# Rescheduling the operand sums of the seven-product (Winograd-style) FFN down projection, and re-homing the buffer for its first sum

A Trainium2 kernel in Tile, reviewed for correctness before it was run.

## The reference

~~~python
import jax, jax.numpy as jnp
from jax import lax
import numpy as np
D_MODEL = 1024
BATCH = 1
SEQ = 512
DEPTH = 1
EPS = 1e-6
NEG_INF = -1e30
FORCE_SCORE = 1e4
N_BRANCH = 3
GMLP_WIDTH = 1024
GMLP_GROUPS = 4
GMLP_GROUP_DIM = GMLP_WIDTH // GMLP_GROUPS
GMLP_CHUNK = 128
NSA_HEADS = 16
NSA_KV_GROUPS = 4
NSA_HEAD_DIM = 64
NSA_HPG = NSA_HEADS // NSA_KV_GROUPS
NSA_Q_WIDTH = NSA_HEADS * NSA_HEAD_DIM
NSA_KV_WIDTH = NSA_KV_GROUPS * NSA_HEAD_DIM
CMP_BLOCK = 32
CMP_STRIDE = 16
CMP_HIDDEN = 256
SEL_BLOCK = 64
SEL_TOP_N = 16
WINDOW = 512
NSA_Q_CHUNK = 64
RNN_WIDTH = 1024
RNN_HEADS = 16
RNN_HEAD_DIM = RNN_WIDTH // RNN_HEADS
CONV_WIDTH = 4
LRU_C = 8.0
D_FF = -(-8 * D_MODEL // (3 * 256)) * 256
IN_SPLITS = (GMLP_WIDTH, GMLP_WIDTH, NSA_Q_WIDTH, 6 * NSA_KV_WIDTH, N_BRANCH * NSA_HEADS, RNN_WIDTH, RNN_WIDTH, N_BRANCH * D_MODEL)
D_IN = sum(IN_SPLITS)
kernel_name = "hybrid_gmlp_nsa_rglru_block"
def rms_norm(x, g):
    xf = x.astype(jnp.float32)
    y = xf * lax.rsqrt(jnp.mean(xf * xf, axis=-1, keepdims=True) + EPS)
    return (y * g.astype(jnp.float32)).astype(x.dtype)
def layer_norm(x, g, b):
    xf = x.astype(jnp.float32)
    mu = jnp.mean(xf, axis=-1, keepdims=True)
    var = jnp.mean(jnp.square(xf - mu), axis=-1, keepdims=True)
    y = (xf - mu) * lax.rsqrt(var + EPS) * g.astype(jnp.float32) + b.astype(jnp.float32)
    return y.astype(x.dtype)
def gmlp_mixer(u, v, ln_g, ln_b, w_s, b_s):
    B, S, _ = u.shape
    n_chunks = S // GMLP_CHUNK
    vn = layer_norm(v, ln_g, ln_b).reshape(B, n_chunks, GMLP_CHUNK, GMLP_GROUPS, GMLP_GROUP_DIM)
    causal = jnp.tril(jnp.ones((GMLP_CHUNK, GMLP_CHUNK), w_s.dtype))
    w = w_s * causal
    mixed = jnp.einsum('gts,bnsgd->bntgd', w, vn) + b_s.T[None, None, :, :, None]
    return u * mixed.reshape(B, S, GMLP_WIDTH)
def nsa_mixer(q, k_cmp, v_cmp, k_slc, v_slc, k_win, v_win, branch_gates,
              pe_k, pe_v, wk1, wk2, wv1, wv2):
    B, S, _ = q.shape
    G, HP, DH = NSA_KV_GROUPS, NSA_HPG, NSA_HEAD_DIM
    scale = DH ** -0.5
    qh = q.reshape(B, S, G, HP, DH).transpose(0, 2, 3, 1, 4)
    def kv_heads(t):
        return t.reshape(B, S, G, DH).transpose(0, 2, 1, 3)
    k_cmp, v_cmp, k_slc, v_slc, k_win, v_win = map(kv_heads, (k_cmp, v_cmp, k_slc, v_slc, k_win, v_win))
    pos = jnp.arange(S)
    n_cmp = (S - CMP_BLOCK) // CMP_STRIDE + 1
    blk_idx = jnp.arange(n_cmp)[:, None] * CMP_STRIDE + jnp.arange(CMP_BLOCK)[None, :]
    def compress(t, pe, w1, w2):
        blocks = t[:, :, blk_idx] + pe
        flat = blocks.reshape(B, G, n_cmp, CMP_BLOCK * DH)
        return jax.nn.gelu(flat @ w1) @ w2
    kc = compress(k_cmp, pe_k, wk1, wk2)
    vc = compress(v_cmp, pe_v, wv1, wv2)
    cmp_end = jnp.arange(n_cmp) * CMP_STRIDE + CMP_BLOCK - 1
    valid_c = cmp_end[None, :] <= pos[:, None]
    s_c = jnp.einsum('bghsd,bgnd->bghsn', qh, kc).astype(jnp.float32) * scale
    s_c = jnp.where(valid_c, s_c, NEG_INF)
    p_c = jax.nn.softmax(s_c, axis=-1) * jnp.any(valid_c, axis=-1)[:, None].astype(jnp.float32)
    o_cmp = jnp.einsum('bghsn,bgnd->bghsd', p_c.astype(vc.dtype), vc)
    n_sel = S // SEL_BLOCK
    c_start = np.arange(n_cmp) * CMP_STRIDE
    s_start = np.arange(n_sel) * SEL_BLOCK
    overlap = np.clip(np.minimum(c_start[:, None] + CMP_BLOCK, s_start[None, :] + SEL_BLOCK)
                      - np.maximum(c_start[:, None], s_start[None, :]), 0, None) / CMP_BLOCK
    overlap = jnp.asarray(overlap, jnp.float32)
    imp = jnp.einsum('bghsn,nj->bgsj', p_c, overlap)
    cur = (pos // SEL_BLOCK)[:, None]
    j = jnp.arange(n_sel)[None, :]
    forced = (j == 0) | (j == cur) | (j == cur - 1)
    imp = jnp.where(forced, FORCE_SCORE, jnp.where(j > cur, NEG_INF, imp))
    top_n = min(SEL_TOP_N, n_sel)
    _, sel_idx = lax.top_k(imp, top_n)
    k_sb = k_slc.reshape(B, G, n_sel, SEL_BLOCK, DH)
    v_sb = v_slc.reshape(B, G, n_sel, SEL_BLOCK, DH)
    pad = jnp.zeros((B, G, WINDOW, DH), k_win.dtype)
    k_wp = jnp.concatenate([pad, k_win], axis=2)
    v_wp = jnp.concatenate([pad, v_win], axis=2)
    gather = jax.vmap(jax.vmap(lambda blocks, ix: blocks[ix]))
    C = NSA_Q_CHUNK
    n_chunks = S // C
    q_ch = jnp.moveaxis(qh.reshape(B, G, HP, n_chunks, C, DH), 3, 0)
    idx_ch = jnp.moveaxis(sel_idx.reshape(B, G, n_chunks, C, top_n), 2, 0)
    def chunk_fn(args):
        c, qc, ic = args
        t = c * C + jnp.arange(C)
        kg = gather(k_sb, ic)
        vg = gather(v_sb, ic)
        kpos = ic[..., None] * SEL_BLOCK + jnp.arange(SEL_BLOCK)
        s = jnp.einsum('bghcd,bgckld->bghckl', qc, kg).astype(jnp.float32) * scale
        s = jnp.where((kpos <= t[:, None, None])[:, :, None], s, NEG_INF)
        p = jax.nn.softmax(s.reshape(B, G, HP, C, top_n * SEL_BLOCK), axis=-1).reshape(s.shape)
        o_s = jnp.einsum('bghckl,bgckld->bghcd', p.astype(vg.dtype), vg)
        kw = lax.dynamic_slice_in_dim(k_wp, c * C, WINDOW + C, axis=2)
        vw = lax.dynamic_slice_in_dim(v_wp, c * C, WINDOW + C, axis=2)
        wpos = c * C - WINDOW + jnp.arange(WINDOW + C)
        wmask = (wpos[None, :] >= 0) & (wpos[None, :] <= t[:, None]) & (wpos[None, :] > t[:, None] - WINDOW)
        sw = jnp.einsum('bghcd,bgkd->bghck', qc, kw).astype(jnp.float32) * scale
        sw = jnp.where(wmask, sw, NEG_INF)
        o_w = jnp.einsum('bghck,bgkd->bghcd', jax.nn.softmax(sw, axis=-1).astype(vw.dtype), vw)
        return o_s, o_w
    o_slc, o_win = lax.map(chunk_fn, (jnp.arange(n_chunks), q_ch, idx_ch))
    o_slc = jnp.moveaxis(o_slc, 0, 3).reshape(B, G, HP, S, DH)
    o_win = jnp.moveaxis(o_win, 0, 3).reshape(B, G, HP, S, DH)
    g = jax.nn.sigmoid(branch_gates).reshape(B, S, G, HP, N_BRANCH).transpose(0, 2, 3, 1, 4)
    o = g[..., 0:1] * o_cmp + g[..., 1:2] * o_slc + g[..., 2:3] * o_win
    return o.transpose(0, 3, 1, 2, 4).reshape(B, S, NSA_Q_WIDTH)
def rglru_mixer(xr, gate, conv_w, conv_b, w_a, b_a, w_x, b_x, lam):
    B, S, _ = xr.shape
    xc = lax.conv_general_dilated(xr, conv_w[:, None, :], window_strides=(1,),
                                  padding=[(CONV_WIDTH - 1, 0)],
                                  dimension_numbers=('NWC', 'WIO', 'NWC'),
                                  feature_group_count=RNN_WIDTH) + conv_b
    xh = xc.reshape(B, S, RNN_HEADS, RNN_HEAD_DIM)
    r = jax.nn.sigmoid(jnp.einsum('bshi,hio->bsho', xh, w_a).reshape(B, S, RNN_WIDTH) + b_a)
    i = jax.nn.sigmoid(jnp.einsum('bshi,hio->bsho', xh, w_x).reshape(B, S, RNN_WIDTH) + b_x)
    log_a = -LRU_C * r.astype(jnp.float32) * jax.nn.softplus(-lam.astype(jnp.float32))
    a = jnp.exp(log_a)
    b_in = jnp.sqrt(-jnp.expm1(2.0 * log_a)) * (i * xc).astype(jnp.float32)
    def combine(left, right):
        a1, b1 = left
        a2, b2 = right
        return a2 * a1, a2 * b1 + b2
    _, h = lax.associative_scan(combine, (a, b_in), axis=1)
    return h.astype(xr.dtype) * jax.nn.gelu(gate)
def hybrid_layer(x, g_pre_mix, g_post_mix, g_pre_ffn, g_post_ffn, w_in,
                 gmlp_ln_g, gmlp_ln_b, gmlp_ws, gmlp_bs,
                 nsa_pe_k, nsa_pe_v, nsa_wk1, nsa_wk2, nsa_wv1, nsa_wv2,
                 rnn_conv_w, rnn_conv_b, rnn_wa, rnn_ba, rnn_wx, rnn_bx, rnn_lam,
                 w_br_a, w_br_b, w_br_c, w_o, w_ffn_in, w_ffn_out):
    B, S, _ = x.shape
    h = rms_norm(x, g_pre_mix)
    z = h @ w_in
    split_points = [int(p) for p in np.cumsum(IN_SPLITS)[:-1]]
    u, v, q, kv, nsa_g, xr, rg, mg = jnp.split(z, split_points, axis=-1)
    k_cmp, v_cmp, k_slc, v_slc, k_win, v_win = jnp.split(kv, 6, axis=-1)
    y_a = gmlp_mixer(jax.nn.gelu(u), jax.nn.gelu(v), gmlp_ln_g, gmlp_ln_b, gmlp_ws, gmlp_bs)
    y_b = nsa_mixer(q, k_cmp, v_cmp, k_slc, v_slc, k_win, v_win, nsa_g,
                    nsa_pe_k, nsa_pe_v, nsa_wk1, nsa_wk2, nsa_wv1, nsa_wv2)
    y_c = rglru_mixer(xr, rg, rnn_conv_w, rnn_conv_b, rnn_wa, rnn_ba, rnn_wx, rnn_bx, rnn_lam)
    gates = jax.nn.sigmoid(mg).reshape(B, S, N_BRANCH, D_MODEL)
    merged = (gates[:, :, 0] * (y_a @ w_br_a)
              + gates[:, :, 1] * (y_b @ w_br_b)
              + gates[:, :, 2] * (y_c @ w_br_c))
    x = x + rms_norm(merged @ w_o, g_post_mix)
    hf = rms_norm(x, g_pre_ffn)
    f_gate, f_up = jnp.split(hf @ w_ffn_in, 2, axis=-1)
    f = (jax.nn.silu(f_gate) * f_up) @ w_ffn_out
    return x + rms_norm(f, g_post_ffn)
def setup_inputs(seed: int = 0) -> dict:
    key = jax.random.key(seed)
    keys = iter(jax.random.split(key, 48))
    L = DEPTH
    def nrm(shape, scale):
        return jax.random.normal(next(keys), shape, jnp.float32) * scale
    def gain(n):
        return 1.0 + nrm((L, n), 0.05)
    u_lam = jax.random.uniform(next(keys), (L, RNN_WIDTH), jnp.float32, minval=0.9, maxval=0.999)
    a0 = u_lam ** (1.0 / LRU_C)
    rnn_lam = jnp.log(a0) - jnp.log1p(-a0)
    return {
        "x": nrm((BATCH, SEQ, D_MODEL), 1.0),
        "g_pre_mix": gain(D_MODEL),
        "g_post_mix": gain(D_MODEL),
        "g_pre_ffn": gain(D_MODEL),
        "g_post_ffn": gain(D_MODEL),
        "w_in": nrm((L, D_MODEL, D_IN), D_MODEL ** -0.5),
        "gmlp_ln_g": gain(GMLP_WIDTH),
        "gmlp_ln_b": nrm((L, GMLP_WIDTH), 0.05),
        "gmlp_ws": nrm((L, GMLP_GROUPS, GMLP_CHUNK, GMLP_CHUNK), GMLP_CHUNK ** -0.5),
        "gmlp_bs": 1.0 + nrm((L, GMLP_GROUPS, GMLP_CHUNK), 0.1),
        "nsa_pe_k": nrm((L, CMP_BLOCK, NSA_HEAD_DIM), 0.1),
        "nsa_pe_v": nrm((L, CMP_BLOCK, NSA_HEAD_DIM), 0.1),
        "nsa_wk1": nrm((L, CMP_BLOCK * NSA_HEAD_DIM, CMP_HIDDEN), (CMP_BLOCK * NSA_HEAD_DIM) ** -0.5),
        "nsa_wk2": nrm((L, CMP_HIDDEN, NSA_HEAD_DIM), CMP_HIDDEN ** -0.5),
        "nsa_wv1": nrm((L, CMP_BLOCK * NSA_HEAD_DIM, CMP_HIDDEN), (CMP_BLOCK * NSA_HEAD_DIM) ** -0.5),
        "nsa_wv2": nrm((L, CMP_HIDDEN, NSA_HEAD_DIM), CMP_HIDDEN ** -0.5),
        "rnn_conv_w": nrm((L, CONV_WIDTH, RNN_WIDTH), CONV_WIDTH ** -0.5),
        "rnn_conv_b": nrm((L, RNN_WIDTH), 0.05),
        "rnn_wa": nrm((L, RNN_HEADS, RNN_HEAD_DIM, RNN_HEAD_DIM), RNN_HEAD_DIM ** -0.5),
        "rnn_ba": nrm((L, RNN_WIDTH), 0.1),
        "rnn_wx": nrm((L, RNN_HEADS, RNN_HEAD_DIM, RNN_HEAD_DIM), RNN_HEAD_DIM ** -0.5),
        "rnn_bx": nrm((L, RNN_WIDTH), 0.1),
        "rnn_lam": rnn_lam,
        "w_br_a": nrm((L, GMLP_WIDTH, D_MODEL), GMLP_WIDTH ** -0.5),
        "w_br_b": nrm((L, NSA_Q_WIDTH, D_MODEL), NSA_Q_WIDTH ** -0.5),
        "w_br_c": nrm((L, RNN_WIDTH, D_MODEL), RNN_WIDTH ** -0.5),
        "w_o": nrm((L, D_MODEL, D_MODEL), D_MODEL ** -0.5),
        "w_ffn_in": nrm((L, D_MODEL, 2 * D_FF), D_MODEL ** -0.5),
        "w_ffn_out": nrm((L, D_FF, D_MODEL), D_FF ** -0.5),
    }
def reference(x, g_pre_mix, g_post_mix, g_pre_ffn, g_post_ffn, w_in,
              gmlp_ln_g, gmlp_ln_b, gmlp_ws, gmlp_bs,
              nsa_pe_k, nsa_pe_v, nsa_wk1, nsa_wk2, nsa_wv1, nsa_wv2,
              rnn_conv_w, rnn_conv_b, rnn_wa, rnn_ba, rnn_wx, rnn_bx, rnn_lam,
              w_br_a, w_br_b, w_br_c, w_o, w_ffn_in, w_ffn_out):
    for l in range(DEPTH):
        x = hybrid_layer(x, g_pre_mix[l], g_post_mix[l], g_pre_ffn[l], g_post_ffn[l], w_in[l],
                         gmlp_ln_g[l], gmlp_ln_b[l], gmlp_ws[l], gmlp_bs[l],
                         nsa_pe_k[l], nsa_pe_v[l], nsa_wk1[l], nsa_wk2[l], nsa_wv1[l], nsa_wv2[l],
                         rnn_conv_w[l], rnn_conv_b[l], rnn_wa[l], rnn_ba[l], rnn_wx[l], rnn_bx[l], rnn_lam[l],
                         w_br_a[l], w_br_b[l], w_br_c[l], w_o[l], w_ffn_in[l], w_ffn_out[l])
    return x
_drawn_inputs = setup_inputs
def setup_inputs(seed=0):
    import zlib
    import numpy as np
    out = dict(_drawn_inputs(seed))
    spreads = {}
    factors = {'gmlp_ln_g': 2.929,
     'gmlp_ln_b': 3.15,
     'nsa_pe_k': 27.419,
     'rnn_ba': 6.715,
     'rnn_bx': 4.619,
     'nsa_pe_v': 2.864}
    for name, (base, spread) in spreads.items():
        noise = np.random.default_rng([zlib.crc32(name.encode()), seed]).standard_normal(out[name].shape)
        drawn = base * np.exp(spread * noise) if base else spread * noise
        out[name] = __import__('jax').numpy.asarray(drawn.astype(out[name].dtype))
    for name, factor in factors.items():
        out[name] = (out[name] * factor).astype(out[name].dtype)
    return out
~~~

## The kernel before

This version deadlocked:

~~~text
DeadlockException: Deadlock detected!
Tile bs_1339_9029 (needed by I-9030, InstDMACopy from kernel.py::1184) is waiting for a slot of tag 'w2' of pool 'phase2' (bufs=1); all of that tag's slots are held by fs1_1229_7547.
Tile raw_1424_9798 (needed by I-9799, InstDMACopy from kernel.py::155) is waiting for a slot of tag 'raw' of pool 'stage' (bufs=2); all of that tag's slots are held by raw_1400_9575, raw_1413_9693.
Tile fs_1410_9668 (needed by I-9669, InstActivation from kernel.py::87) is waiting for a slot of tag 'mo' of pool 'phase2' (bufs=4); all of that tag's slots are held by bs_1349_9173, bs_1350_9203, bs_1377_9365, bs_1378_9368.
If the tiles on a line above must be live at the same time, raise bufs= for their tag or give some of them another tag.
  line 1473, in kernel: with tile.TileContext(nc) as tc:
~~~

Parts that the change does not touch are left out, as marked.

~~~python
from contextlib import ExitStack, nullcontext
import concourse.bass as bass
import concourse.tile as tile
from concourse import mybir
from concourse._compat import with_exitstack
import concourse._compat as _compat
def _quiet(msg, *args, **kwargs):
    pass
_compat.warn_once_per_call_stack = _quiet
_compat.log.warn_once_per_call_stack = _quiet
try:
    import concourse.bass as _b
    _b.log.warn_once_per_call_stack = _quiet
except Exception:
    pass
F32 = mybir.dt.float32
F32R = mybir.dt.float32r
I32 = mybir.dt.int32
AF = mybir.ActivationFunctionType
OP = mybir.AluOpType
PSUM = bass.MemoryType.PSUM
S = 512
D = 1024
NK = 8
G = 4
NCMP = 31
NFF = 22
EPS = 1e-6
GELU_K = 0.044715
GELU_C = 0.7978845608028654
V_PRE, V_POST, V_PREF, V_POSTF, V_LNG, V_LNB = 0, 8, 16, 24, 32, 40
V_CW, V_CB, V_BA, V_BX, V_LAM = 48, 80, 88, 96, 104
NVEC = 112
T_XR, T_U, T_CMP, T_QKV, T_MG = 0, 16, 24, 28, 40
OUT_SHAPE = (S, D)
@with_exitstack
def hybrid_block(ctx: ExitStack, tc: tile.TileContext, A, out):
    nc = tc.nc
    V, SC, GP, PE, SY = nc.vector, nc.scalar, nc.gpsimd, nc.tensor, nc.sync
    const = ctx.enter_context(tc.tile_pool(name="const", bufs=1))
    mid = ctx.enter_context(tc.tile_pool(name="mid", bufs=1))
    stage = ctx.enter_context(tc.tile_pool(name="stage", bufs=2))
    merge = ctx.enter_context(tc.tile_pool(name="merge", bufs=1))
    wts = ctx.enter_context(tc.tile_pool(name="wts", bufs=2))
    big = ctx.enter_context(tc.tile_pool(name="big", bufs=1))
    early = tc.tile_pool(name="early", bufs=1)
    shared = early.__enter__()
    phase = [None]
    TAGS = {"h": 4, "y": 4, "m": 2}
    PHASES = ({"slab": 3, "wab": 2, "vt": 2, "xc": 1}, {"q": 2, "k": 1, "v": 1, "P": 2, "yb": 2, "mask": 1}, {"mo": 4, "x": 2, "gb": 1, "f": 1, "w2": 1})
    BANKS = [{"mm": 6, "tr": 2}, {"mm": 3, "sc": 2, "tr": 2, "o": 1}, {"mm": 6, "tr": 2}]
    psum = [None, None, None]
    def next_banks(i):
        if psum[0]:
            psum[0].__exit__(None, None, None)
        psum[0] = tc.tile_pool(name=f"psum{i}", bufs=1, space=PSUM, reuse_waits="tile")
        psum[1:] = psum[0].__enter__(), BANKS[i]
    def next_phase(i):
# ... lines 59 to 62 left out
        phase[0] = tc.tile_pool(name=f"phase{i}", bufs=1, reuse_waits="tile")
# ... lines 64 to 71 left out
    def slab(name, dt=F32, tag="slab", shape=(4, S)):
        pool, bufs = (merge if tag == "m" else big, TAGS[tag]) if tag in TAGS else phase_pool[tag]
        return pool.tile([128, *shape], dt, tag=tag, name=nm(name), bufs=bufs)
    def row(name, dt=F32, tag="row"):
        return mid.tile([128, S], dt, tag=tag, name=nm(name), bufs={"row": 6, "q32": 2, "tg": 2}[tag])
    def bank(tag):
        return psum[1].tile([128, S], F32, tag=tag, name=nm(tag), bufs=psum[2][tag])
# ... lines 79 to 108 left out
    FILL = (3, 2, 3, 8)
# ... lines 110 to 125 left out
    HEAD, LASTV = 2, 2
# ... lines 127 to 129 left out
    NQ, NP = 4, NFF // 2
    NS = 2 * NQ
    fo = {}
    for n in (1, 2, 5, 3, 6, 7, 4):
        if n in (6, 7, 4):
            wlist.append((A["w_fo"][NP + NS + (6, 7, 4).index(n)], None))
        wlist += [((n, q), None) for q in range(NQ)]
    wlist += [(A["w_fo"][i], None) for i in range(NS, NP)]
    wready = {}
    wnext = [0]
    wfirst = []
    def wload(upto):
        while wnext[0] < min(upto, wlimit[0]):
            i = wnext[0]
            ap, tag = wlist[i]
            if isinstance(ap, tuple):
                hi = wts.tile([128, 1024], F32R, tag="hi", name=nm("hi"), bufs=3)
                lo = wts.tile([128, 1024], F32R, tag="lo", name=nm("lo"), bufs=3)
                fo["prep"](*ap, hi, lo)
                wready[i] = (hi, lo)
                wnext[0] += 1
                continue
            raw = stage.tile([128, 1024], F32, tag="raw", name=nm("raw"), bufs=2)
# ... lines 153 to 157 left out
            if tag == "gate":
                hi = lo = wts.tile([128, 1024], F32R, tag="hi", name=nm("hi"), bufs=3)
# ... lines 160 to 168 left out
            else:
                hi = wts.tile([128, 1024], F32R, tag="hi", name=nm("hi"), bufs=3)
                lo = wts.tile([128, 1024], F32R, tag="lo", name=nm("lo"), bufs=3)
# ... lines 172 to 184 left out
    def passes(ps, hi, lo, xh, xl, m=128, n0=0, n1=S):
        t = 0
        for k in range(NK):
            for w, x in ((hi, xh), (hi, xl), (lo, xh)):
                res["mm"] = PE.matmul(ps[:m, n0:n1], w[:, k * 128:k * 128 + m], x[k][:, n0:n1], start=(t == 0),
                          stop=(t == 3 * NK - 1))
                t += 1
                if t % 6 == 0 and t < 3 * NK:
                    yield
    def matrix(ps, xh, xl, m=128):
# ... lines 195 to 198 left out
    def const0(shape, name):
        return phase_pool["slab"][0].tile(shape, F32, name=name, bufs=1)
# ... lines 201 to 209 left out
    warm = const.tile([128, 1], F32, name="warm")
    V.memset(warm, 0.0)
    SC.activation(warm, warm, AF.Exp)
    ident = const.tile([128, 128], F32, name="ident")
# ... lines 214 to 216 left out
    cmask = shared.tile([128, 4, 32], F32, name="cmask")
# ... lines 218 to 221 left out
    seen = const.tile([128, 1], F32, name="seen")
# ... lines 223 to 225 left out
    def rsqrt(dst, src, n, scale, eps):
        a = const.tile([128, 8], F32, tag="rs_a", name=nm("rs_a"), bufs=2)[:, :n]
        ib = const.tile([128, 8], I32, tag="rs_i", name=nm("rs_i"), bufs=2)[:, :n]
        t = const.tile([128, 8], F32, tag="rs_t", name=nm("rs_t"), bufs=2)[:, :n]
# ... lines 230 to 236 left out
    def rsqrt2(dst, src, n, under=None):
        a = const.tile([128, 8], F32, tag="rs_a", name=nm("rs_a"), bufs=2)[:, :n]
        t = const.tile([128, 8], F32, tag="rs_t", name=nm("rs_t"), bufs=2)
# ... lines 240 to 272 left out
    wload(3)
    xr = [slab("xrow", shape=(2, D)) for _ in range(2)]
    SY.dma_start(xr[0], A["x"][:, 0:2, :])
    wload(4)
# ... lines 277 to 279 left out
    ssx = const.tile([128, 4], F32, name="ssx")
    rstd = const.tile([128, 4], F32, name="rstd")
    rmul = const.tile([128, 3, 4], F32, name="rmul")
# ... lines 283 to 344 left out
    def load_wab():
        raw = slab("wabr", shape=(2, NK, 128))
        SY.dma_start(raw, A["wab"])
        hi = slab("wabh", F32R, "wab", (2, NK, 128))
# ... lines 349 to 419 left out
    def gmlp_prep():
        gw = slab("gw", tag="wab", shape=(3, S)).rearrange("p i (g t) -> p i g t", g=G)
        wsT, rwb = gm["ws"], gm["rwb"] = gw[:, 0], gw[:, 1:3]
        GP.dma_start(wsT, A["wsT"])
# ... lines 424 to 433 left out
    def v_half(f):
        if f == 0:
            gm["v"] = [slab("vt", tag="vt", shape=(2, D)) for _ in range(2)]
        b = [bank("mm") for _ in range(4)]
        def product(c, i, kk, t, hi, lo):
            k = 2 * i + kk
            x, w = ((gh, hi), (gl, hi), (gh, lo))[t]
            res["mm"] = PE.matmul(b[c], x[k][:, c * 128:(c + 1) * 128], w[:, kk * 512:kk * 512 + 512],
                                  start=(k == 0 and t == 0), stop=(k == NK - 1 and t == 2))
        for i in range(4 - LASTV):
            hi, lo = unit()
# ... lines 445 to 464 left out
    def v_norm():
        st = const0([128, 4, 2, 6], "bnst")
        ag = const.tile([128, 4, 2], F32, name="bnag")
        sd = const.tile([128, 2, 4], F32, name="bnsd")
# ... lines 469 to 483 left out
    def u_tile(j):
# ... lines 485 to 496 left out
        cb = shared.tile([128, 1, 128], F32, tag="cb", name=nm("cb"), bufs=2)
# ... lines 498 to 507 left out
    gates = shared.tile([128, 4, 64], F32, name="gates")
    kcb = shared.tile([128, G, 64], F32, name="kcb")
    vch = shared.tile([128, S], F32R, name="vch")
    vcl = shared.tile([128, S], F32R, name="vcl")
    GP.memset(kcb, 0.0)
    comp = {}
    def gate_tile():
        ps = bank("mm")
        w, _ = unit()
        for k in range(NK):
            for t, x in enumerate((hh, hl)):
                PE.matmul(ps, w[:, k * 128:k * 128 + 128], x[k], start=(k == t == 0), stop=(k == NK - 1 and t == 1))
            if k % 4 == 3:
                yield
# ... lines 522 to 532 left out
    def cmp_tile(i):
        kv, pr = divmod(i, 2)
        if i == 0:
            x = slab("xcmp", tag="xc", shape=(2, G, 8, 32))
            comp[0], comp[1] = x[:, 0], x[:, 1]
        X = comp[kv]
# ... lines 539 to 551 left out
    def compress(kv):
        w1 = [slab("w1", tag="wab", shape=(8, 256)) for _ in range(2)]
        for i in range(2):
            SC.dma_start(w1[i], A["cw1"][kv, :, 8 * i:8 * i + 8, :])
        w2 = const0([128, 2, 64], nm("cw2"))
        GP.dma_start(w2, A["cw2"][kv])
        pe = const0([128, 1, 32], nm("cpe"))
        GP.dma_start(pe[:, 0], A["cpe"][kv])
        X = [slab("x1", shape=(G, 8, 32)), comp[kv]]
# ... lines 561 to 584 left out
        if kv == 0:
            pk = bank("tr")
            for m in range(2):
                PE.matmul(pk[:64, :124], w2[:, m, :], h[:, m, :], start=(m == 0), stop=(m == 1))
            src = pk[:64, :124].rearrange("p (g n) -> p g n", g=G)
            SC.activation(kcb[0:64, :, 0:31], src, AF.Copy, scale=0.5)
            SC.activation(kcb[64:128, :, 32:63], src, AF.Copy, scale=0.5)
        else:
# ... lines 593 to 598 left out
            for g in range(G):
                for m in range(2):
                    PE.matmul(pk[:, g * 64:(g + 1) * 64], h4[m][:, g].rearrange("p j n -> p (j n)"),
                              w2[:, m, :], start=(m == 0), stop=(m == 1))
            src = pk[:, :256].rearrange("p (g d) -> p g d", g=G)
            vrow = row("vcb")
# ... lines 605 to 614 left out
    def q_tile(g, p):
        if p == 0:
            at[g] = dict(q=slab("q", F32R, "q"), q32=[None, None])
        Q = at[g]["q"]
# ... lines 619 to 629 left out
    def k_tile(g):
        K = slab("K", F32R, "k", (2, 2, S))
# ... lines 632 to 641 left out
    def v_pair(n):
        us = [unit() for _ in range(2)]
        bs = [bank("mm") for _ in range(2)]
        for c in range(4):
            q = slice(c * 128, (c + 1) * 128)
            ps = bs[c // 2][:, c % 2 * 256:c % 2 * 256 + 256]
            for k in range(NK):
                hi, lo = us[k // 4]
                ws = slice(k % 4 * 256, k % 4 * 256 + 256)
                for t, (x, w) in enumerate(((hh, hi), (hh, lo), (hl, hi))):
                    PE.matmul(ps, x[k][:, q], w[:, ws], start=(k == 0 and t == 0), stop=(k == NK - 1 and t == 2))
                if k % 4 == 3:
                    yield
            if c == 1:
                while n == 1 and 1 not in done:
                    yield
                VV = slab("V", F32R, "v", (4, 2, 2, 2, 64))
# ... lines 659 to 665 left out
    def cmp_attn(g):
# ... lines 667 to 674 left out
        P = row("pc").rearrange("p (a h n) -> p a h n", a=4, h=4)
        P3 = P.rearrange("p a h n -> p (a h) n")
        st = mid.tile([128, 2, 4, 4], F32, tag="pcst", name=nm("pcst"), bufs=2)
# ... lines 678 to 694 left out
        PT = [row("pct", F32R) for _ in range(2)]
# ... lines 696 to 707 left out
    class Unit:
# ... lines 709 to 716 left out
        def scores(self, j):
            g, a, n, brs = self.g, self.a, self.n, self.brs
            w = len(brs)
            if j == 0:
                self.T = slab("P", tag="P")
                self.st = mid.tile([128, 3, 4, w], F32, tag="ast", name=nm("ast"), bufs=3)
# ... lines 723 to 753 left out
        def values(self, br, kt):
            g, a = self.g, self.a
            if br == 0 and kt == 0:
                Unit.po[g, a] = bank("o")
            po, VV = Unit.po[g, a], at["v", g // 2]
            ph, pl = self.pt.pop((br, kt))
            for t, x in enumerate((ph, pl)):
                PE.matmul(po, VV[:, kt, g % 2, br].rearrange("p i d -> p (i d)"), x,
                          start=(br == 0 and kt == 0 and t == 0), stop=(br == 1 and kt == a and t == 1))
            if br == 1 and kt == a:
                o = Unit.po.pop((g, a)).rearrange("p (c r q) -> p c r q", c=2, r=2)
                for r in range(2):
# ... lines 766 to 769 left out
    def mask_in():
        mask[0] = slab("mask", tag="mask", shape=(S,))
        GP.memset(mask[0], 0.0)
        GP.affine_select(mask[0][:, 384:], mask[0][:, 384:], pattern=[[-1, 128]], compare_op=OP.is_ge,
                         fill=-1e30, base=0, channel_multiplier=1)
    def attention(fills):
        slot = [0]
        LAG_T, LAG_V, LAG_C, LAG_K = 3, 3, 4, 3
        def steps(g, slots):
            units = [Unit(g, 0, (0, 1)), Unit(g, 1, (0, 1))] + [Unit(g, a, (br,)) for a in range(2, 4) for br in range(2)]
            SQ = [(n, j) for n in range(len(units)) for j in range(4)]
            TQ = [(n, b) for n, u in enumerate(units) for b in u.blocks]
            VQ = list(TQ)
# ... lines 783 to 786 left out
            while SQ or TQ or VQ:
# ... lines 788 to 791 left out
                while room > 0:
                    if VQ and tslot.get(VQ[0], 1e9) + LAG_V <= t and g in cmp_done:
                        n, b = VQ.pop(0)
                        units[n].values(*b)
                        c = 0.43
                    elif TQ and sdone.get(TQ[0][0], 1e9) + LAG_T <= t and len(TQ) + 3 > len(VQ):
                        n, b = TQ.pop(0)
                        units[n].turn(*b)
# ... lines 800 to 802 left out
                        c = 0.41
                    elif SQ and ns < 2 and (SQ[0][0] < 2 or SQ[0][0] - 2 in tdone):
                        n, j = SQ.pop(0)
                        ns += 1
# ... lines 807 to 825 left out
        for g, fill in enumerate(fills):
# ... lines 827 to 830 left out
            for kind, gen in fill:
                while kind == "k" and more:
                    more = next(body, False)
                    slot[0] += 1
                    cmp_step()
                for _ in gen:
                    slot[0] += 1
                    age += 1
                    cmp_step()
                    if age > LAG_K and next(body, None) is None:
                        more = False
                        done.add(g)
# ... lines 843 to 869 left out
    def branch_part(b, j, y):
        ps = bank("mm")
        yield from matrix(ps, y["h"], y["l"])
        if "m" not in mg:
            mg["m"] = Pair("merged", tag="m")
        t = mg.pop((b, j))
# ... lines 876 to 885 left out
    def rows_in():
        gb = slab("gb", tag="gb", shape=(2, D))
        res["gb"] = gb
        SC.dma_start(gb[:, 0], bass.AP(tensor=A["grow"].tensor, offset=A["grow"].offset, ap=[[0, 128], [1, D]]))
# ... lines 890 to 892 left out
        V.tensor_scalar(gb[:, 1], gb[:, 1], -0.5, None, op0=OP.mult)
        xs = [slab("xr", tag="x", shape=(2, D)) for _ in range(2)]
        for i in range(2):
            SC.dma_start(xs[i], A["x"][:, 2 * i:2 * i + 2, :])
        res["x"] = [xs[c // 2][:, c % 2, :] for c in range(4)]
        res["ss"] = const.tile([128, 4, 4], F32, name="ss")
# ... lines 899 to 901 left out
    def wo_pass(c0):
# ... lines 903 to 906 left out
        for k in range(NK):
# ... lines 908 to 910 left out
            for c in (c0, c0 + 1):
                q = slice(c * 128, (c + 1) * 128)
                for f in range(2):
                    fs = slice(f * 512, f * 512 + 512)
                    for t, (x, w) in enumerate(((mg["h"], hi), (mg["h"], lo), (mg["l"], hi))):
                        res["mm"] = PE.matmul(b[c, f], x[k][:, q], w[:, fs], start=(k == 0 and t == 0),
                                  stop=(k == NK - 1 and t == 2))
                yield
        res["wo", c0] = b
    ff = {"h": {}, "l": {}, "r": []}
    def wo_norm(c0):
# ... lines 922 to 950 left out
        for f in range(2):
            for c in cs:
# ... lines 953 to 960 left out
                q = slice(c * 128, (c + 1) * 128)
                if c == c0 and f == 0:
                    ff["x", c0 // 2] = slab("xf", tag="m" if c0 else "f", shape=(2, 4, 256))
                t = ff["x", c0 // 2][:, f, :, (c - c0) * 128:(c - c0) * 128 + 128]
                SC.activation(t, pt.rearrange("p (k t) -> p k t", k=4), AF.Copy)
# ... lines 966 to 968 left out
                yield 1
                if c0 and (c, f) == (c0, 1):
                    yield 1
    def f_raw(j):
# ... lines 973 to 977 left out
    def ffn_out(j, pg, pu):
        s = row("silu")
        res["silu"] = SC.activation(s, pg, AF.Silu)
        V.tensor_mul(f_raw(j), s, pu)
    def f_split(i):
        t = slab("fs", F32R, "mo" if i == NP - 1 else "y", (2, 2, S))
        for j in range(2):
            ff["h"][2 * i + j], ff["l"][2 * i + j] = t[:, j, 0, :], t[:, j, 1, :]
            split(ff["r"][2 * i + j], t[:, j, 0, :], t[:, j, 1, :])
    def ffn_head(n):
# ... lines 988 to 996 left out
        for j in range(n):
            for k0 in range(0, NK, 4):
                for i in (2 * j, 2 * j + 1):
                    hi, lo = us[i]
                    for k in range(k0, k0 + 4):
                        for t, (w, x) in enumerate(((hi, res["fh"]), (hi, res["fl"]), (lo, res["fh"]))):
                            PE.matmul(bs[i][:, 256:], w[:, k * 128:k * 128 + 128], x[k][:, 256:], start=(k == t == 0),
                                      stop=(k == NK - 1 and t == 2))
                        if k % 2:
                            yield
            ffn_out(j, bs[2 * j], bs[2 * j + 1])
    def tokens():
# ... lines 1009 to 1013 left out
        def make(n):
# ... lines 1015 to 1020 left out
            else:
                V.tensor_sub(b21, b21, b22)
        def halve(n):
            split(src[n], *(t[n].rearrange("p i k t -> p i (k t)")[:, i] for i in range(2)))
        return make, halve
    def first_weights():
        ff["raw"] = [slab("rawp", tag="w2", shape=(2, 1024))]
        pair_load(HEAD)
        for _ in range(9):
            yield
        w = [tuple(wts.tile([128, 1024], F32R, tag=t, name=nm(t), bufs=3) for t in ("hi", "lo")) for _ in range(3)]
        ff["ring"] = w
        ff["prep"] = pair_prep(HEAD)
        for _ in range(4):
            next(ff["prep"])
            yield
    def last_weights():
        for _ in range(4):
            yield
        with tc.issue_after(res["xr"].ins), tc.issue_after(res["root0"].ins):
            next(ff["prep"], None)
        yield
        while ("x", 1) not in ff:
            yield
        ff["f0"] = slab("f", tag="m")
        yield
    def begin_pairs():
        make, halve = tokens()
        make(1)
        yield 1
        halve(1)
        yield 1
        pair_buffers()
# ... lines 1054 to 1056 left out
        yield 1
        halve(2)
        yield 1
        halve(3)
        make(4)
        ff["raw"].append(slab("rawp", tag="m", shape=(2, 1024)))
        pair_load(HEAD + 1)
        yield 1
        yield 1
        halve(4)
        yield 1
    wa = {}
    def pair_buffers():
        first = slab("f", tag="h")
        ff["unit"] = [slab("u", F32R, "h", (2, 1024)) for _ in range(2)]
        ff["hf"] = [first, slab("f", tag="h")]
        ff["ring"] += [(u[:, 0], u[:, 1]) for u in ff["unit"]]
    def pair_load(j):
        if HEAD <= j < NFF:
            SY.dma_start(ff["raw"][(j - HEAD) % 2], A["w_fi"][2 * j:2 * j + 2].rearrange("u p n -> p u n"))
    def pair_prep(j):
        if j >= NFF:
            return
        raw = ff["raw"][(j - HEAD) % 2]
        r4 = raw.rearrange("p u (h n) -> p (u h) n", h=2)
        a11, a12, a21, a22 = (r4[:, i] for i in range(4))
        g = [ff["ring"][(3 * (j - HEAD) + i) % 5] for i in range(3)]
        w = wa[j] = {}
        def halves(u, *names):
            for i, n in enumerate(names):
                w[n] = tuple(t[:, 512 * i:512 * i + 512] for t in u)
        split(raw[:, 0], *g[0])
        halves(g[0], "a11", "a12")
        s13 = stage.tile([128, 1024], F32, tag="raw", name=nm("s13"), bufs=2)
        V.tensor_tensor(s13.rearrange("p (i n) -> p i n", i=2), r4[:, 0:4:3], a21[:, None, :].to_broadcast([128, 2, 512]),
                        op=OP.subtract)
        yield
        split(s13, *g[1])
        halves(g[1], "s3", "s1")
        yield
        w["a22"] = row("a22h", F32R, "tg"), row("a22l", F32R, "q32")
        split(a22, *w["a22"])
        V.tensor_add(a21, s13[:, 512:], a11)
        yield
        V.tensor_sub(a22, a12, a21)
        yield
        split(raw[:, 1], *g[2])
        halves(g[2], "s2", "s4")
        pair_load(j + 2)
        yield
    def product_parts(ps, j, a, b, start=True):
        (hi, lo), (xh, xl) = wa[j][a], ff["b"][b]
        for k in range(4):
            for t, (w, x) in enumerate(((hi, xh), (hi, xl), (lo, xh))):
                res["mm"] = PE.matmul(ps, w[:, k * 128:k * 128 + 128], x[:, k], start=(start and k == t == 0),
                                      stop=(k == 3 and t == 2), skip_group_check=True)
            if k % 2:
                yield
    def pairs():
        def product(*a):
            for _ in product_parts(*a):
                pass
        def last(j):
            z, r1, r2 = wa[j]["z"], wa[j]["r1"], wa[j]["r2"]
            product(z, j, "a22", 4, False)
            SC.activation(r2[:, :256], z, AF.Copy)
            V.tensor_mul(f_raw(j), r1, r2)
            del wa[j]
        for j in range(HEAD, NFF):
            prep = pair_prep(j + 1)
            z, y = ff["zy"] if j == HEAD else (bank("mm")[:, :256], bank("mm"))
            r1, r3 = row("r1"), row("r3")
            if j == NFF - 2:
                down_load("c", 0, "w2")
            if j > HEAD:
                product(z, j, "a11", 11)
            if j == NFF - 1:
                down_load("c", 2, "y")
            SC.activation(r1[:, :256], z, AF.Copy)
            yield
            product(y[:, 256:], j, "s1", 1, j > HEAD)
            SC.activation(r3[:, :256], y[:, 256:], AF.Copy)
            if j == NFF - 1:
                down_load("b", 0, "mo")
            next(prep, None)
            yield
            if j > HEAD:
                last(j - 1)
            next(prep, None)
            yield
            product(z, j, "s2", 2, False)
            SC.activation(r1[:, 256:], z, AF.Copy)
            if j == NFF - 1:
                down_load("b", 2, "mo")
            next(prep, None)
            yield
            if j > HEAD:
                product(y[:, :256], j, "a12", 21, False)
            next(prep, None)
            yield
            product(y[:, 256:], j, "s4", 22, False)
            V.tensor_add(r1, y, r1)
            res["silu"] = SC.activation(r1, r1, AF.Silu)
            next(prep, None)
            yield
            r2 = row("r2")
            product(z, j, "s3", 3, False)
            SC.activation(r2[:, 256:], z, AF.Copy)
            V.tensor_add(r2[:, 256:], r2[:, 256:], r3[:, :256])
            wa[j].update(z=z, r1=r1, r2=r2)
            next(prep, None)
            yield
            q = (j - 6) // 4
            if q >= 0 and j % 4 in (2, 3):
                fo_sum(("s1", "s3")[j % 4 - 2], q)
        wlimit[0] = len(wlist)
        wload(2 * HEAD + W0 + 1)
        ff["last"] = last
        yield
    def fo_rows(k, h, q):
        w = A["w_fo"][NP * h + 2 * q:NP * h + 2 * q + 2].rearrange("u p n -> p u n")
        return w[:, :, 512 * k:512 * k + 512]
    def down_load(name, q, tag):
        t = slab("bs", tag=tag, shape=(2, 2, S))
        k, h = {"c": (0, 0), "b": (1, 0), "d": (1, 1)}[name]
        for i in range(2):
            fo[name, q + i] = t[:, i]
            (GP if name == "d" else SY).dma_start(t[:, i], fo_rows(k, h, q + i))
    def down_add(name, q, k, h):
        GP.dma_start(fo[name, q], fo_rows(k, h, q), accum_op=OP.add)
    def down_begin():
        s1 = slab("fs1", tag="w2", shape=(NQ, 2, 256))
        fo["s1"] = s1
        fo["n"] = 0
        fo["a"] = {}
        def prep(n, q, hi, lo):
            a, b, after = {1: ("a11", "c", (0, 1)), 2: ("a12", "b", None), 5: ("s1", "c", (1, 1)),
                           6: ("a11", "c", (1, 0)), 3: ("a12", "d", (0, 1)), 7: ("a21", "d", None),
                           4: ("a22", "c", None)}[n]
            e = (2, 3, 0, 1)[fo["n"] % 4]
            fo["n"] += 1
            split(fo[b, q], *(t.rearrange("p (i n) -> p i n", i=2) for t in (hi, lo)))
            if after:
                down_add(b, q, *after)
            u = ff["unit"][e // 2][:, e % 2].rearrange("p (l i t) -> p l i t", l=2, i=2)
            fo["a"][n, q] = u[:, 0], u[:, 1]
            split(fo[a, q], u[:, 0], u[:, 1])
        fo["prep"] = prep
    def fo_sum(name, q):
        if "prep" not in fo:
            down_begin()
        if ("s1", q) not in fo:
            for i in range(2):
                for h in range(2):
                    fo[f"a{h + 1}{i + 1}", q] = ff["slab", q][:, i:4:2, 256 * h:256 * h + 256]
            fo["s1", q] = fo["s1"][:, q]
        d, x, y, op = {"s1": ("s1", "a21", "a22", OP.subtract), "s3": ("a21", "a11", "a21", OP.subtract),
                       "s2": ("a11", "s1", "a11", OP.subtract), "s4": ("a12", "a12", "a11", OP.add)}[name]
        V.tensor_tensor(fo[d, q], fo[x, q], fo[y, q], op=op)
    def down():
        w, x, z = ([bank(t) for _ in range(2)] for t in ("tr", "mm", "mm"))
        y = []
        s1, s5 = [row("s1", tag="tg") for _ in range(2)], [row("s5", tag="q32") for _ in range(2)]
        late = slab("late", tag="y")
        s12, res["gf"] = ([late[:, i + m] for m in range(2)] for i in (0, 2))
        begun = set()
        with tc.issue_after(res["silu"].ins):
            SC.activation(warm, warm, AF.Sqrt)
        def mac(ps, *ops):
            for i, (a, b) in enumerate(ops):
                PE.matmul(ps, a, b, start=id(ps) not in begun, stop=i == len(ops) - 1, skip_group_check=True)
                begun.add(id(ps))
        def block(h, c, i, hi, lo):
            ps = {(0, 0): y, (0, 1): w, (1, 0): z, (1, 1): x}[c // 2, h][c % 2]
            q = slice(c * 128, (c + 1) * 128)
            for kk in range(2):
                ah, al = ff["h"][2 * i + kk][:, q], ff["l"][2 * i + kk][:, q]
                bh, bl = (t[:, kk * 512:kk * 512 + 512] for t in (hi, lo))
                mac(ps, (ah, bh), (ah, bl), (al, bh))
        def product(n, q):
            ps = {1: z, 6: z, 7: z, 4: z, 2: y, 5: w, 3: w}[n]
            bh, bl = unit()
            ah, al = fo["a"].pop((n, q))
            for i in range(2):
                f = slice(512 * i, 512 * i + 512)
                for m in range(2):
                    t = slice(128 * m, 128 * m + 128)
                    mac(ps[m], (ah[:, i, t], bh[:, f]), (ah[:, i, t], bl[:, f]), (al[:, i, t], bh[:, f]))
        def plain(h, i):
            u = unit()
            for c in range(4):
                block(h, c, i, *u)
        def close(h, c):
            ss = res["ss"]
            if "y" not in res:
                res["y"] = Pair("yo", tag="mo")
            yo = res["y"].t[h][:, c, :]
            ps, s = {(0, 0): (y, s1), (0, 1): (w, s12), (1, 0): (z, None), (1, 1): (x, s5)}[c // 2, h]
            j = row("junk")
            if s:
                V.tensor_add(yo, ps[c % 2], s[c % 2])
                SC.activation(j, yo, AF.Square, accum_out=ss[:, h, c:c + 1])
                V.tensor_mul(yo, yo, res["gf"][h])
            else:
                SC.activation(j, ps[c % 2], AF.Square, accum_out=ss[:, h, c:c + 1])
                V.tensor_mul(yo, ps[c % 2], res["gf"][h])
            if h == 1:
                V.tensor_scalar(ss[:, 3, c:c + 1], ss[:, 1, c:c + 1], 1.0 / D, EPS, op0=OP.mult, op1=OP.add)
                return
            t = const.tile([128, 3], F32, tag="cl", name=nm("cl"), bufs=2)
            root, a, u = (t[:, i:i + 1] for i in range(3))
            r = ss[:, 2, c:c + 1]
            SC.activation(root, ss[:, 0, c:c + 1], AF.Sqrt, scale=1.0 / D, bias=ss[:, 3, c:c + 1])
            V.tensor_scalar(a, ss[:, 0, c:c + 1], 1.0 / D, ss[:, 3, c:c + 1], op0=OP.mult, op1=OP.add)
            V.reciprocal(r, root)
            V.scalar_tensor_tensor(u, r, a, r, op0=OP.mult, op1=OP.mult)
            V.scalar_tensor_tensor(r, u, -3.0, r, op0=OP.add, op1=OP.mult)
            cut = [(0, 0, 512), (1, 0, 512)] if c < 3 else [(0, 0, 512), (1, 0, 256), (1, 256, 512)]
            for n, (i, lo, hi) in enumerate(cut):
                yo = res["y"].t[i][:, c, lo:hi]
                fs = slice(i * 512 + lo, i * 512 + hi)
                V.scalar_tensor_tensor(yo, yo, r, res["x"][c][:, fs], op0=OP.mult, op1=OP.add)
                (SC if n == 1 else SY).dma_start(out[c * 128:(c + 1) * 128, fs], yo)
        def products(n, *work):
            work = list(work)
            for q in range(NQ):
                product(n, q)
                for f in work[-(-q * len(work) // NQ):-(-(q + 1) * len(work) // NQ)]:
                    f[0](*f[1:])
        def sums(name):
            return [(fo_sum, name, q) for q in range(NQ)]
        def vector(i):
            SC.dma_start(res["gf"][i], bass.AP(tensor=A["grow"].tensor, offset=A["grow"].offset + 2 * D + 512 * i,
                                               ap=[[0, 128], [1, 512]]))
        def halve(i):
            V.tensor_scalar(res["gf"][i], res["gf"][i], -0.5, None, op0=OP.mult)
        def bridge():
            ff["last"](NFF - 1)
            y.extend(bank("mm") for _ in range(2))
        products(1, (bridge,))
        for m in range(2):
            SC.activation(s1[m], z[m], AF.Copy)
        for q in (0, 2):
            down_load("d", q, "mo")
        products(2, *sums("s2"))
        products(5, *sums("s4"))
        for m in range(2):
            SC.activation(s5[m], w[m], AF.Copy)
        products(3, (f_split, NS), (vector, 0), (f_split, NS + 1), (vector, 1))
        plain(1, NS)
        products(6, (f_split, NS + 2), (halve, 0), (halve, 1))
        for m in range(2):
            SC.activation(s12[m], z[m], AF.Copy, scale=-1.0)
        plain(1, NS + 1)
        products(7)
        for m in range(2):
            V.tensor_sub(s5[m], s5[m], z[m])
        plain(1, NS + 2)
        products(4, *((close, 1, c) for c in range(4)))
        us = [unit() for _ in range(NS, NP)]
        for c in range(4):
            for i, u in enumerate(us):
                block(0, c, NS + i, *u)
            close(0, c)
    def run(main, side=None, rate=1.0):
        credit = 0.0
        late = []
        for m in main:
            for w in m:
                for x in late:
                    x[0] -= 1
                if late and late[0][0] <= 0:
                    if next(late[0][1], 0) == 0:
                        late.pop(0)
                if w:
                    late.append([w, m])
                    break
                credit += rate
                while side is not None and credit >= 1.0:
                    credit -= 1.0
                    if next(side, 0) == 0:
                        side = None
            credit += rate
        for _, m in late:
            for _ in m:
                pass
        if side is not None:
            for _ in side:
                pass
    def seq(*gens):
        for g in gens:
            for _ in g:
                yield 1
    def both(a, b):
        for _ in a:
            next(b, None)
            yield 1
        for _ in b:
            yield 1
    def four(tile, b):
        return [tile(b, c) for c in range(4)]
    def qkv(g):
        return [q_tile(g, 0), q_tile(g, 1), k_tile(g)] + ([v_pair(g // 2)] if g % 2 == 0 else [])
    def branch(b, y, j0=0, j1=8):
        r = []
        for j in range(j0, j1):
            r += [gate_part(b, j), branch_part(b, j, y)]
        return r
    def ahead_of(b, y):
        return [x for j in range(8) for x in [branch_part(b, j, y)] + ([gate_part(b, j + 2)] if j < 6 else [])]
    run([v_half(0), v_half(1), cmp_tile(0)], seq(norm(), load_wab()))
    run(four(xr_tile, 0) + [gate_tile()])
    run(four(rg_tile, 0) + [cmp_tile(1)] + four(xr_tile, 1), seq(rec_batch(0), rec_out(0)), 0.45)
    run(four(rg_tile, 1) + [cmp_tile(2), cmp_tile(3), gate_part("c", 0), compress(0), gate_part("c", 1)],
        seq(rec_batch(1), rec_out(1)), 0.45)
    yc["h"], yc["l"] = ([yc[n, k // 4][:, k % 4, :] for k in range(NK)] for n in "hl")
    run(ahead_of("c", yc), seq(compress(1), gmlp_prep(), v_norm()))
    run([u_tile(j) for j in range(8)])
    next_phase(1)
    next_banks(1)
    mask_in()
    run(qkv(0))
    run([], seq(cmp_attn(0)))
    fill = [("a", x) for x in branch("a", ya)]
    fills = []
    for g in range(G):
        fills.append(fill[:FILL[g]])
        fill = fill[FILL[g]:]
        if g < G - 1:
            fills[g] += list(zip("qqkv", qkv(g + 1)))
    fills[G - 1] += [("b", yb_split(gate_part("b", 0), 0, 3)), ("b", yb_split(gate_part("b", 1), 3, 6))]
    attention(fills)
    run([yb_split((), 6, 8)])
    next_phase(2)
    next_banks(2)
    res["pt"] = bank("tr")
    rows_in()
    run(ahead_of("b", yb))
    with tc.issue_after(res["tanh"].ins):
        SC.activation(warm, warm, AF.Sqrt)
    run([wo_pass(0)], first_weights())
    run([wo_pass(2)], wo_norm(0))
    run([ffn_head(HEAD)], seq(both(wo_norm(2), last_weights()), begin_pairs()))
    run([pairs()])
    down()
    phase[0].__exit__(None, None, None)
    psum[0].__exit__(None, None, None)
def _tiles(w):
    k, n = w.shape
    return w.reshape(k // 128, 128, n // 128, 128).transpose(2, 1, 0, 3)
def _cols(v):
    return v.reshape(-1, 128).T
def _layout(inp):
    import numpy as np
    f = {k: np.asarray(v) for k, v in inp.items()}
    f = {k: (v if k == "x" else v[0]) for k, v in f.items()}
# ... lines 1413 to 1461 left out
def kernel(**inputs):
# ... lines 1463 to 1468 left out
    for name, a in arrays.items():
        feed[f"in_{name}"] = a
        aps[name] = nc.dram_tensor(f"in_{name}", a.shape, mybir.dt.from_np(a.dtype), kind="ExternalInput").ap()
    out = nc.dram_tensor("out", (S, D), F32, kind="ExternalOutput").ap()
# ... lines 1473 to 1477 left out
~~~

## The change

The previous build deadlocked because the long-lived `fs1` tile held the only `w2` slot that the first `c` weight load needed. This version puts `fs1` in tag `y`, takes it only once the gate/up pairs are finished, and sets up all the quadrant views in `down_begin`. The `s1` and `s3` sums move out of the `pairs` loop and run as vector work beside the matmuls of the down projection. `f_split(NS + 1)` moves later so that a `y` slot can be used again once `s1` is dead; `f_split(NS + 2)`, whose tile is in tag `mo`, moves later too.

~~~diff
--- before.py
+++ after.py
@@ -1165,11 +1165,9 @@
             V.tensor_add(r2[:, 256:], r2[:, 256:], r3[:, :256])
             wa[j].update(z=z, r1=r1, r2=r2)
             next(prep, None)
             yield
-            q = (j - 6) // 4
-            if q >= 0 and j % 4 in (2, 3):
-                fo_sum(("s1", "s3")[j % 4 - 2], q)
+        down_begin()
         wlimit[0] = len(wlist)
         wload(2 * HEAD + W0 + 1)
         ff["last"] = last
         yield
@@ -1184,10 +1182,15 @@
             (GP if name == "d" else SY).dma_start(t[:, i], fo_rows(k, h, q + i))
     def down_add(name, q, k, h):
         GP.dma_start(fo[name, q], fo_rows(k, h, q), accum_op=OP.add)
     def down_begin():
-        s1 = slab("fs1", tag="w2", shape=(NQ, 2, 256))
-        fo["s1"] = s1
+        s1 = slab("fs1", tag="y", shape=(NQ, 2, 256))
+        for q in range(NQ):
+            f = ff["slab", q]
+            for i in range(2):
+                for h in range(2):
+                    fo[f"a{h + 1}{i + 1}", q] = f[:, i:4:2, 256 * h:256 * h + 256]
+            fo["s1", q] = s1[:, q]
         fo["n"] = 0
         fo["a"] = {}
         def prep(n, q, hi, lo):
             a, b, after = {1: ("a11", "c", (0, 1)), 2: ("a12", "b", None), 5: ("s1", "c", (1, 1)),
@@ -1202,15 +1205,8 @@
             fo["a"][n, q] = u[:, 0], u[:, 1]
             split(fo[a, q], u[:, 0], u[:, 1])
         fo["prep"] = prep
     def fo_sum(name, q):
-        if "prep" not in fo:
-            down_begin()
-        if ("s1", q) not in fo:
-            for i in range(2):
-                for h in range(2):
-                    fo[f"a{h + 1}{i + 1}", q] = ff["slab", q][:, i:4:2, 256 * h:256 * h + 256]
-            fo["s1", q] = fo["s1"][:, q]
         d, x, y, op = {"s1": ("s1", "a21", "a22", OP.subtract), "s3": ("a21", "a11", "a21", OP.subtract),
                        "s2": ("a11", "s1", "a11", OP.subtract), "s4": ("a12", "a12", "a11", OP.add)}[name]
         V.tensor_tensor(fo[d, q], fo[x, q], fo[y, q], op=op)
     def down():
@@ -1292,20 +1288,20 @@
             V.tensor_scalar(res["gf"][i], res["gf"][i], -0.5, None, op0=OP.mult)
         def bridge():
             ff["last"](NFF - 1)
             y.extend(bank("mm") for _ in range(2))
-        products(1, (bridge,))
+        products(1, (bridge,), *sums("s1"))
         for m in range(2):
             SC.activation(s1[m], z[m], AF.Copy)
         for q in (0, 2):
             down_load("d", q, "mo")
         products(2, *sums("s2"))
         products(5, *sums("s4"))
         for m in range(2):
             SC.activation(s5[m], w[m], AF.Copy)
-        products(3, (f_split, NS), (vector, 0), (f_split, NS + 1), (vector, 1))
+        products(3, (f_split, NS), (vector, 0), (vector, 1), *sums("s3"))
         plain(1, NS)
-        products(6, (f_split, NS + 2), (halve, 0), (halve, 1))
+        products(6, (f_split, NS + 1), (halve, 0), (halve, 1), (f_split, NS + 2))
         for m in range(2):
             SC.activation(s12[m], z[m], AF.Copy, scale=-1.0)
         plain(1, NS + 1)
         products(7)
~~~

## The check

The check is the build for the chip, then a run in the instruction-level simulator with its race detector on. The run must end, and the outputs must be finite and agree with the reference within bounds. The ways it can end:

A. it passes
B. a data race: two accesses to the same memory (SBUF, PSUM or DRAM) that nothing orders, a PSUM bank conflict among them
C. a semaphore race: a wait that different increments can meet, or an increment or clear that is not ordered with a wait and can change what the wait sees
D. deadlock or hang: instructions wait on each other for ever, whether the build finds the cycle, the simulator stops, or the run times out
E. NaN or inf turns up in an output or on the way
F. wrong values: finite, but they differ from the reference by more than the check allows
G. a read of memory that was never written or still holds another tile's data, or an access out of bounds
H. the build refuses the kernel: no space, an operand or instruction that the hardware rules do not allow, or a check of the builder such as low-precision accumulation
I. the chip stops the program with an error

## The review, before the run

**Slots (the old failure).** Tag `w2` now holds only the first `rawp`, then `c0`. `rawp` slot 0 is last used by `pair_prep(20)`, which runs during trip 19. `down_load("c", 0, "w2")` comes at trip 20, so this cycle is gone.

Tag `y` has 4 slots. The first writes in code order are:
- `c2` at j=21
- `fs1`, with the `s1` sums in `products(1)`
- `fs` for pair 8 in `products(3)`
- `late`, through `vector(0)`, in `products(3)`
- `fs` for pair 9 in `products(6)`

The old deadlock report lists no waiter on `y`, although `c2`, two `fs` tiles and `late` all wanted it. So four slots do come free. The fifth tile needs `fs1` released. Its last readers are the `s2` sums and the preps of n=5, and none of them depends on pair 9. No cycle found.

Tag `mo`: `b0` and `b2` die after the n=2 preps. That leaves room for the `fs` of pair 10, then the first `yo` tile; the second can take a slot of `d0` or `d2`, which die after the n=7 preps. Safe.

**Prep order.** `down_begin()` runs before the `wload` that may call `fo["prep"]`. `s1` is finished in `products(1)`, before any n=5 prep. `s4` for each q is issued before the n=3 prep of that q under a three-buffer look-ahead. The `unit()` order still matches `wlist`: 3, plain 8, 6, plain 9, 7, plain 10, 4.

**DMA accumulation.** `down_add` follows the split that reads the old bytes, and the next reader is a tracked access to the same tile. The Trainium skill, "DMA: Bandwidth & Descriptors", requires such accumulates to be separated by completion waits. Tile supplies those here.

**Algebra.** Write b11..b22 for the quadrants of the weight. From `prep`:
- p1 = a11·b11
- p2 = a12·b21
- p5 = s1·(b11+b12)
- p3 = s4·b22
- p6 = s2·(b11+b12+b22)
- p7 = s3·(b12+b22)
- p4 = a22·(b11+b12+b21+b22)

The sums are s1 = a21−a22, s2 = s1−a11 and s4 = a12+s2. The evacuations give:
- C11 = p1+p2
- C12 = p5+p3−p1−p6, which reduces to a11·b12 + a12·b22, as wanted
- C21 = p1+p6+p7+p4
- C22 = p5−p1−p6−p7

Without p7, C21 is a21(b11+b12+b22) + a22·b21 − a11(b12+b22). It is right only if s3 = a11−a21, with the **original** a11. C22 imposes the same condition.

**Least trusted place: the order of `s2` and `s3`.** Both use `fo["a11", q]`, a view into the f slab. `"s2": ("a11", "s1", "a11", OP.subtract)` overwrites that view in place, during `products(2, *sums("s2"))`. `"s3": ("a21", "a11", "a21", OP.subtract)` is unchanged, but now runs in `products(3, ..., *sums("s3"))`.

Before the change, `s3` ran inside `pairs` at trips 7, 11, 15 and 19, ahead of every `s2`. Now it reads a11 = s2 and stores s2−a21 = −a11−a22. With a11=1, a21=2, a22=3 the right value is −1, and the stored value is −4.

Tile keeps the program's read-after-write order, so every run gives this value and no race is reported. n=7 then multiplies it by b12+b22. The error (a21−2·a11−a22)(b12+b22) enters C21, and enters C22 with the opposite sign. Those are both column halves of tokens 256–511, over 16 of the 22 f row tiles. The error is as large as the FFN output, and the final RMS norm does not remove it. Tokens 0–255 are unaffected.

**Other checks.** The views of shape (2, 256) agree between slab and `fs1`. All of `fs1` is written before it is read. The sums stay in fp32. No PSUM bank or matmul start flag changes. Nothing here makes a NaN.

Chances: A 4%, B 1%, C 1%, D 6%, E 1%, F 84%, G 1%, H 1%, I 1%.

Forecast: F.

## The result

The version gave wrong values.

~~~text
output 0 (1, 512, 1024): relative error 4.345e-01 (under 2e-2 is asked for); farthest at (0, 291, 744): -4.568338871002197 for 0.7955062389373779
~~~

## The repair

A later version passed the same check. Against the failing version:

~~~diff
--- before.py
+++ after.py
@@ -1200,20 +1200,23 @@
             fo["n"] += 1
             split(fo[b, q], *(t.rearrange("p (i n) -> p i n", i=2) for t in (hi, lo)))
             if after:
                 down_add(b, q, *after)
             u = ff["unit"][e // 2][:, e % 2].rearrange("p (l i t) -> p l i t", l=2, i=2)
             fo["a"][n, q] = u[:, 0], u[:, 1]
             split(fo[a, q], u[:, 0], u[:, 1])
         fo["prep"] = prep
     def fo_sum(name, q):
-        d, x, y, op = {"s1": ("s1", "a21", "a22", OP.subtract), "s3": ("a21", "a11", "a21", OP.subtract),
-                       "s2": ("a11", "s1", "a11", OP.subtract), "s4": ("a12", "a12", "a11", OP.add)}[name]
+        if name == "s3":
+            V.scalar_tensor_tensor(fo["a21", q], fo["a22", q], -1.0, fo["a11", q], op0=OP.mult, op1=OP.subtract)
+            return
+        d, x, y, op = {"s1": ("s1", "a21", "a22", OP.subtract), "s2": ("a11", "s1", "a11", OP.subtract),
+                       "s4": ("a12", "a12", "a11", OP.add)}[name]
         V.tensor_tensor(fo[d, q], fo[x, q], fo[y, q], op=op)
     def down():
         w, x, z = ([bank(t) for _ in range(2)] for t in ("tr", "mm", "mm"))
         y = []
         s1, s5 = [row("s1", tag="tg") for _ in range(2)], [row("s5", tag="q32") for _ in range(2)]
         late = slab("late", tag="y")
         s12, res["gf"] = ([late[:, i + m] for m in range(2)] for i in (0, 2))
         begun = set()
         with tc.issue_after(res["silu"].ins):
~~~

## Why

**The fault.** The change moved the `s3` sums past the `s2` sums without changing the formula for `s3`. Both use the same storage, `fo["a11", q]`, a view into the f slab.

`"s2": ("a11", "s1", "a11", OP.subtract)` writes its result over a11. The tuple is destination, first operand, second operand, operation, so after `s2` the view holds a21 − a22 − a11.

`"s3": ("a21", "a11", "a21", OP.subtract)` needs the original a11, because it is meant to store a11 − a21.

**The order before.** In the old `pairs` loop, `q = (j - 6) // 4` and `j % 4 in (2, 3)` put `s1` at trips 6, 10, 14 and 18. They put `s3` at trips 7, 11, 15 and 19. Every `s2` came later, in `down()`, so `s3` would have read the original a11; that build deadlocked, so it was never run.

**The order after.** The calls run `products(2, *sums("s2"))`, then `products(5, *sums("s4"))`, then `products(3, ..., *sums("s3"))`. For every q, `s3` now reads a11 after `s2` has replaced it. It stores (a21 − a22 − a11) − a21 = −a11 − a22.

**How this reaches the output.** Product 7 multiplies a21 by b12 + b22, where b11 to b22 are the weight quadrants. Its left operand is off by a21 − 2·a11 − a22. `z` takes p7 directly. `V.tensor_sub(s5[m], s5[m], z[m])` takes it with the opposite sign. Those two become the two column halves of token blocks c = 2 and 3, which are tokens 256 to 511.

The farthest point printed, (0, 291, 744), is token 291 in column half 1. That is `close(1, 2)`, which adds `x` and `s5`, so it lies in the damaged region.

The size also fits. Suppose the quadrants are independent and equally spread, and count variance per f tile. The error has variance 8 · 6 · 2 = 96 against 22 for the true row. After the RMS norm the squared difference is about 2 − 2·√(22/118) ≈ 1.14, on half of the tokens. The output is a sum of three terms of roughly unit variance, so √(0.57/3) ≈ 0.44. The tool printed 4.345e-01. This is an estimate, and the tool's exact definition of relative error is not shown.

**The repair.** It replaces the `s3` formula with
`V.scalar_tensor_tensor(fo["a21", q], fo["a22", q], -1.0, fo["a11", q], op0=OP.mult, op1=OP.subtract)`.

This computes −a22 − a11, with a11 already holding `s2`: −a22 − (a21 − a22 − a11) = a11 − a21. That is the operand product 7 needs. No sum writes a22, so it still has its original value.

The line therefore cures the fault and does not merely quiet the check. It also ties `s3` to running after `s2`: moving it back ahead would break it again. The rest of the repair's diff sends `s3` to this line with an early return, removes the `s3` entry and reflows the dictionary for `s1`, `s2` and `s4`, whose formulas are unchanged.

A second cure would keep the old formula and run each q's `s3` after its `s1` and before its `s2`. That was not run.

**What is not settled.** Only one point and one total error are printed, so no run shows directly that tokens 0 to 255 were right. The move of `fs1` to tag `y` and the later `f_split` calls stand unchanged in the version that passed, so they did not cause this failure.

## On a chip

Yes: the code asks for `s2` before `s3` on the same storage, so a chip that keeps the dependency would also compute −a11 − a22 and give wrong values for tokens 256 to 511 with no error. This rests on the code's arithmetic; no chip run is shown.

## The review in hindsight

The forecast of F was right, and the cause it named is the one the repair removes. The deciding step was working out what product 7 requires from the two evacuations that use it. The review then asked which value `fo["a11", q]` holds when `s3` reads it. It set the old trips 7, 11, 15 and 19 against the new place in `products(3, ...)`, after `sums("s2")`. The numeric example, −4 in place of −1, closed the point.

One small inaccuracy: it called the error "as large as the FFN output". Under equal, independent quadrants the error has variance 96 against 22, so it is about twice as large in amplitude. This did not affect the forecast. The place the review predicted, tokens 256 to 511 in both column halves, contains the farthest point printed.

## What to carry to other kernels

When steps that update operands in place are reordered, list for each view which formula overwrites it and which formulas still need the old value, then check that list against the new order. Dependency tracking keeps the order that the code states for the accesses it tracks, so a wrong stated order can give steady wrong values and no race report. For a Winograd-style product, expand each output quadrant symbolically from the storage as it stands at each use. A formula may be rewritten for the overwritten value, as the repair did, but then it depends on the new order.
